# A change to a kernel

A Trainium2 kernel in raw Bass. Each change is traced through the code before it is run; then its result is given, and at the end why.

## The inputs

From the reference program:

~~~python
D_MODEL = 1024
BATCH = 1
SEQ = 1024
DEPTH = 1
DEC_BATCH = 1
DEC_SEQ = 64
PAST_LEN = 512
CHUNK = 64
D_LRU = 512
N_LRU_HEADS = 8
LRU_HEAD_DIM = D_LRU // N_LRU_HEADS
CONV_WIDTH = 4
LRU_C = 8.0
D_S5 = 512
S5_GROUP = 16
N_S5_GROUPS = D_S5 // S5_GROUP
S5_STATE = 64
D_MIX = D_LRU + D_S5
D_IN = 2 * D_LRU + D_S5
PEER_HEADS = 8
PEER_NKEYS = 128
PEER_EXPERTS = PEER_NKEYS * PEER_NKEYS
PEER_DQ = 256
PEER_TOPK = 16
PEER_BLOCK = 256
EPS = 1e-6
kernel_name = "hybrid_rglru_s5_peer_stream_step"
~~~

The reference program's inputs, by name, type and shape:

~~~text
x_prompt: float32 [1, 1024, 1024]
x_sample: float32 [1, 64, 1024]
cache_conv: float32 [1, 1, 3, 512]
state_lru: float32 [1, 1, 512]
state_s5_re: float32 [1, 1, 32, 64]
state_s5_im: float32 [1, 1, 32, 64]
c_prompt: float32 [1, 1024]
c_sample: float32 [1, 1024]
w_ada: float32 [1, 1024, 6144]
b_ada: float32 [1, 6144]
norm1: float32 [1, 1024]
norm2: float32 [1, 1024]
w_in: float32 [1, 1024, 1536]
conv_w: float32 [1, 4, 512]
conv_b: float32 [1, 512]
lru_wa: float32 [1, 8, 64, 64]
lru_ba: float32 [1, 512]
lru_wx: float32 [1, 8, 64, 64]
lru_bx: float32 [1, 512]
lru_lam: float32 [1, 512]
s5_a_re: float32 [1, 32, 64]
s5_a_im: float32 [1, 32, 64]
s5_log_dt: float32 [1, 32]
s5_b_re: float32 [1, 32, 64, 16]
s5_b_im: float32 [1, 32, 64, 16]
s5_c_re: float32 [1, 32, 16, 64]
s5_c_im: float32 [1, 32, 16, 64]
s5_d: float32 [1, 512]
s5_w_glu: float32 [1, 512, 512]
s5_b_glu: float32 [1, 512]
gn_lru: float32 [1, 512]
gn_s5: float32 [1, 512]
w_out: float32 [1, 1024, 1024]
peer_wq: float32 [1, 1024, 2048]
peer_keys: float32 [1, 8, 2, 128, 128]
peer_u: float32 [1, 16384, 1024]
peer_v: float32 [1, 16384, 1024]
norm_f: float32 [1024]
~~~

## The kernel

This version passes the check below. Parts that the changes do not touch are left out, as marked.

~~~python
from contextlib import ExitStack
import concourse.bass as bass
from concourse import mybir
F32 = mybir.dt.float32
F32R = mybir.dt.float32r
U32 = mybir.dt.uint32
ALU = mybir.AluOpType
ACT = mybir.ActivationFunctionType
AX = mybir.AxisListType
P = 128
DM = 1024
DK = DM // P
SEQ, DSEQ = 1024, 64
NT = SEQ + DSEQ
L = 8
NC, NCS = SEQ // L, DSEQ // L
# ... lines 17 to 24 left out
NTILE = 9
EPS = 1e-6
SLOTS = NC + 1 + NCS + 1
SFLAT = PAIRS * SLOTS
CHUNKS = [(0, 3, 384), (3, 3, 384), (6, 2, 320)]
NS = 4
NSC = NS * P
ND = NT - NSC
NB = ND // 64
DCHUNKS = [(0, 5, 320), (5, 4, 256)]
NROWS = P * P
STEPS = NS * P // 8
TWO_PI = 6.283185307179586
# ... lines 38 to 43 stand in the diff
for _n, _w in (("cT", 16), ("norm1", 8), ("norm2", 8), ("conv_w", 16), ("conv_b", 4), ("ba", 4), ("bx", 4),
               ("lam", 4), ("bglu", 4), ("gnl", 4), ("gns", 4), ("h0", 4), ("cache", 12), ("are", 16), ("aim", 16),
# ... lines 46 to 65 left out
WOUT, X1, MT, JUNK3 = (4416, 39200), 22272, 31488, 32512
# ... lines 67 to 69 left out
CAND, CW2, D1, D0 = 38016, 40320, 42624, 44928
TURN = (23296, 24320, 25344, 4608, 5632, 6656, 7680)
# ... lines 72 to 78 stand in the diff
        def sb(name, shape, dt=F32):
            return ctx.enter_context(nc.sbuf_tensor(name, shape, dt))
# ... lines 81 to 84 left out
        arena = sb("arena", [P, max(ARENA + NPACK, V01 + 4096)])
        def placed(name, off, n):
            return nc.alloc_sbuf_tensor_at(name, [P, n], F32, offset=base + 4 * off)
# ... lines 88 to 95 stand in the diff
        def rounded(name, off, n):
# ... lines 97 to 102 stand in the diff
        ys_buf, w1_buf = placed("ys", YS5, 4352), placed("w_out1", WOUT[1], 4096)
        w1_hi, w1_lo = rounded("w1_hi", W1H, 4096), rounded("w1_lo", WOUT[1], 4096)
        wo_hi, wo_lo = rounded("wo_hi", WOH, 4096), rounded("wo_lo", WOUT[0], 4096)
        prm = placed("prm", PRM, NPACK)
        ident = sb("ident", [P, P])
        ones = sb("ones", [P, 1])
        iota = sb("iota", [P, P])
        mcol = sb("mcol", [P, 48, 2])
        csil = sb("csil", [P, 16])
        a1 = sb("a1", [P, DK, 2])
        a2 = sb("a2", [P, DK, 2])
        s5c = sb("s5c", [P, 24, PAIRS])
        ssq = sb("ssq", [P, 4 * NTILE])
# ... lines 116 to 122 stand in the diff
        k0d = nc.dram_tensor("k0_dram", (GS, 4096), F32, kind="Internal").ap()
        yd = nc.dram_tensor("y_dram", (8, GS, 4, L, W1), F32, kind="Internal").ap()
        g2d = nc.dram_tensor("g2_dram", (P, DM), F32, kind="Internal").ap()
        x1d = nc.dram_tensor("x1_dram", (P, 9216), F32, kind="Internal").ap()
        def ar(off, n, parts=P):
            return arena[0:parts, off:off + n]
        def seg(buf, off, n, parts=P):
            return buf[0:parts, off:off + n]
# ... lines 131 to 152 left out
        def itc(a, b, n, k):
            return ar(ITR + ND * a, ND)[:, bass.ds(64 * b + n, k)]
        dots = s5c[:, 0:2, 0:8]
        acts = s5c[:, 2:4, 0:8]
        uvi = ar(UVI, 1024).bitcast(U32)
        def table_stored(eng, b):
            eng.wait_ge(s(f"table_out{b}"), 16 * ((P - 1 - b) // NTURN + 1))
# ... lines 160 to 166 stand in the diff
        S = {}
        def s(name):
            if name not in S:
                S[name] = sem(name)
            return S[name]
# ... lines 172 to 226 left out
        def modulated(eng, who, stage, dst, sc, sh):
            for q in range(3):
                for j in range(8):
# ... lines 230 to 232 left out
                    width, g = (512, 0) if q < 2 else (DSEQ, 1)
                    at = NT * j + 512 * q
                    out = dst[:, at:at + width] if dst is h2_buf else ar(dst + at, width)
                    if who == "act":
                        nc.scalar.activation(out, b[:, 0:width], ACT.Identity, bias=mcol[:, sh + j, g:g + 1],
                                scale=sc[:, j, g:g + 1]).then_inc(emptied["act"], 1)
# ... lines 239 to 242 left out
        def _(sp):
            def load(dst, src, name, n=16):
                sp.dma_start(dst, src).then_inc(s(name), n)
# ... lines 246 to 269 left out
            with nc.allow_non_contiguous_dma(reason="last rows of a channel-major buffer"):
                stage_emptied(sp, "z", 12)
                for m in range(ML):
                    sp.dma_start(O["conv_p"][:, m, :], ar(XAP + 1027 * m + 1024, 3)).then_inc(s("states_out"), 16)
                    sp.dma_start(O["conv_s"][:, m, :], ar(XAS + 67 * m + 64, 3)).then_inc(s("states_out"), 16)
            def load_mod(n):
                k, c0 = n % 8, 2048 + 2048 * (n // 8)
# ... lines 277 to 301 left out
            sp.dma_start(O["fin"], fin[:, :]).then_inc(s("states_out"), 16)
            stage_emptied(sp, "modT")
            for half in range(2):
                load((w1_buf if half else wo_buf)[:, :].rearrange("p (k n) -> p k n", k=4),
                     A["w_out"][512 * half:512 * half + 512].rearrange("(k p) n -> p k n", p=P), "w_out_in")
# ... lines 307 to 314 stand in the diff
            for t0, t1 in ((4, 7), (7, 8)):
                sp.wait_ge(s("x1_ready"), t1)
                sp.dma_start(x1d[:, 1024 * t0:1024 * t1], ar(X1 + 1024 * t0, 1024 * (t1 - t0))).then_inc(
                    s("x1_out"), 16)
            sp.wait_ge(s("x1_ready"), NTILE)
            sp.dma_start(x1d[0:DSEQ, 8192:9216], ar(X1 + 8192, 1024, DSEQ)).then_inc(s("x1_out"), 16)
            sp.wait_ge(s("x1_out"), 48)
            sp.wait_ge(s("xn2_ready"), NTILE)
# ... lines 323 to 330 left out
            def turn_table(i, first=False, last=False):
                for r in range(2 * TPH):
                    b = r % NTURN
                    sp.wait_ge(s("ut_moved"), 4 * TPH * i + 2 * r + 2)
                    sp.dma_start(u_table[bass.ds(2 * TPH * P * i + P * r, P), :], turn_buf[b][:, :]).then_inc(
# ... lines 336 to 376 left out
            def load_u(t, e):
                sp.wait_ge(s("s_bank_full"), 4 * t + 2 * e - 2)
                load(seg(u_in_buf, 1024 * e, 1024), A["ut"][bass.ds(2 * t + e, 1)].rearrange("t p n -> (t p) n"),
                     f"u_in{e}")
            def load_c(t, u):
                load(seg(c_in_buf, 1152 * u, 1152), coef[bass.ds(t, 1)].rearrange("t p b e n -> (t p) (b e n)"),
                     f"c_in{u}")
            def load_v(t, r):
                load(v_row_buf(r), A["vt"][bass.ds(t, 1)].rearrange("t p n -> (t p) n"), f"v_in{r}")
            def load_step(t, r, first=False):
# ... lines 387 to 396 stand in the diff
            for t in range(2):
# ... lines 398 to 400 left out
            load_u(2, 0)
            sp.wait_ge(s("w_weighed"), 4)
            sp.wait_ge(s("coef_rest"), 16)
            load_c(2, 0)
            load_u(2, 1)
            load_v(2, 2)
            load_step(3, 3, True)
            with sp.Fori(1, 16) as k:
# ... lines 409 to 425 stand in the diff
        def _(pool):
            nc.gpsimd.memset(ident[:, :], 0.0).then_inc(s("ident_zero"), 1)
# ... lines 428 to 478 left out
            def u_rest_of(t, e):
                o = 1024 * e
                pool.wait_ge(s(f"u_hi_ready{e}"), t + 1)
                nc.gpsimd.tensor_tensor(u_lo[:, o:o + 1024], seg(u_in_buf, o, 1024),
                                        u_hi[:, o:o + 1024].bitcast(F32), ALU.subtract).then_inc(
# ... lines 484 to 490 left out
            def gather(n, table, at):
                nc.gpsimd.indirect_dma_start(
                    out=slot(n), out_offset=None, in_=table,
                    in_offset=bass.IndirectOffsetOnAxis(ap=uvi[:, at:at + 1], axis=0)).then_inc(s(f"ring_in{n}"), 16)
            def u_row(g, p):
                if 8 * g + p >= 4:
                    pool.wait_ge(s("u_rows_done"), 8 * g + p - 3)
# ... lines 498 to 500 left out
            def v_row(g, p):
# ... lines 502 to 507 stand in the diff
            for g in range(STEPS + 1):
                for p in range(8):
                    if g < STEPS:
# ... lines 511 to 516 stand in the diff
            full = lambda ins: ins.then_inc(bank_full, 1)
# ... lines 518 to 538 left out
            def turn(stage, nd, src, srcs, ready):
                for q in range(3):
                    pe.wait_ge(s(ready), min(4 * q + 4, NTILE))
# ... lines 542 to 555 left out
            for t in range(NTILE):
                b = bank_for(pe, "us", t)
                c0, n = cols(t)
# ... lines 559 to 608 left out
            for m in range(ML):
                pe.wait_ge(s("xc_ready"), 2 * (m + 1))
                for gate, name in enumerate(("wa", "wx")):
                    for q in range(3):
                        b = bank_for(pe, "gate", 6 * m + 3 * gate + q)
                        width = CHUNKS[q][2]
# ... lines 615 to 620 left out
            for i in range(6):
                both = [(bank_for(pe, "y", 2 * i + e), y_groups(2 * i + e)) for e in range(2)]
                for b, groups in both:
                    for n, g in enumerate(groups):
                        mm(b[:, W1 * n:W1 * n + W1], tt[:, g, :], ut[:, g, :], start=n == 0, stop=False,
                           skip_group_check=True)
                ends = []
                for n in range(len(both[0][1])):
                    for r in range(2):
                        ends = []
                        for b, groups in both:
                            lo, pair = 64 * (groups[n] % 2), groups[n] // 2
                            ends.append(mm(b[:, W1 * n:W1 * n + W1], oc[r][lo:lo + 64, pair, GS:GS + P],
                                           st[r][lo:lo + 64, pair, 0:W1], start=False, stop=r == 1,
                                           skip_group_check=True))
# ... lines 636 to 662 left out
            def token_sums(half):
                for t in range(NTILE):
                    c0, n = cols(t)
# ... lines 666 to 689 left out
            for t in range(NTILE):
                c0, n = cols(t)
# ... lines 692 to 725 left out
            def query(hd, hb, i, c, q, of=0, tiles=(), first=False):
# ... lines 727 to 729 left out
                k0, nk, width = CHUNKS[q]
# ... lines 731 to 739 left out
            def key_scores(hd, c, first=False):
# ... lines 741 to 745 left out
                for t in range(NTILE):
                    c0, n = cols(t)
# ... lines 748 to 814 left out
            ph = [v[:, :].rearrange("p (k n) -> p k n", k=8) for v in (h_hi, h_lo)]
            def scores(t, j, first=False, b0=0):
                e, q = j // 2, j % 2
                c0, nb, width = DCHUNKS[q]
                w = [v[:, 1024 * e:1024 * e + 1024].rearrange("p (k n) -> p k n", k=8) for v in (u_hi, u_lo)]
# ... lines 820 to 840 stand in the diff
                g = 2 * k + (r // 2 - 1)
                for j in range(4):
                    scores(4 * k + r, j)
                    if u == 0 and j == 0:
# ... lines 845 to 850 stand in the diff
            for j in range(4):
                scores(0, j, True)
            for j in range(4):
                scores(1, j, True, b0=4)
# ... lines 855 to 858 left out
                    turn_step(k, r)
# ... lines 860 to 876 stand in the diff
            done = lambda ins: ins.then_inc(emptied["act"], 1)
            act.wait_ge(s("params_in"), 32)
            av(csil[:, :], par("cT"), ACT.Sigmoid).then_inc(s("csig_ready"), 1)
            av(s5c[:, 0, :], par("ldt"), ACT.Exp).then_inc(s("s5_dt_ready"), 1)
            act.wait_ge(s("s5_lrdt_ready"), 1)
            av(s5c[:, 3, :], s5c[:, 1, :], ACT.Exp).then_inc(s("s5_mag_ready"), 1)
            av(s5c[:, 4, :], s5c[:, 1, :], ACT.Exp, scale=float(L)).then_inc(s("s5_mag_ready"), 1)
            act.wait_ge(s("lam_steps"), 1)
            av(lrc[:, 4:8], lrc[:, 0:4], ACT.Exp, scale=-1.0).then_inc(s("lam_from_act"), 1)
            act.wait_ge(s("lam_steps"), 2)
            av(lrc[:, 12:16], lrc[:, 8:12], ACT.Ln).then_inc(s("lam_from_act"), 1)
            for f in range(2):
                act.wait_ge(s("phase_ready"), f + 1)
                av(s5c[:, 8 + 4 * f, :], s5c[:, 7 + 4 * f, :], ACT.Sin).then_inc(s("sin_ready"), 1)
                av(s5c[:, 9 + 4 * f, :], s5c[:, 7 + 4 * f, :], ACT.Sin, scale=0.5).then_inc(s("sin_ready"), 1)
# ... lines 892 to 894 left out
            act.wait_ge(s("x_in"), 32)
            for t in range(NTILE):
# ... lines 897 to 899 left out
                av(ar(JUNK0, 1024, n), ar(X0 + 1024 * t, 1024, n), ACT.Square, accum_out=ssq[0:n, t:t + 1]).then_inc(
                    s("ssq1"), 1)
            act.wait_ge(s("mean_squares_ready"), 2)
            av(ssq[:, 18:26], ssq[:, 9:17], ACT.Sqrt).then_inc(s("roots_ready"), 1)
            av(ssq[0:DSEQ, 26:27], ssq[0:DSEQ, 17:18], ACT.Sqrt).then_inc(s("roots_ready"), 1)
# ... lines 905 to 948 left out
            for m in range(ML):
                for gate, (dst, bias) in enumerate(((RG, "ba"), (IG, "bx"))):
                    for q in range(3):
                        b = filled(act, "gate", 6 * m + 3 * gate + q)
                        width = CHUNKS[q][2]
# ... lines 954 to 1035 left out
            def head_moves(h, first, last=False):
# ... lines 1037 to 1039 left out
                def q_move(c, q):
                    act.wait_ge(s("q_full"), 3 * (2 * h + c) + q + 1)
                    width = CHUNKS[q][2]
# ... lines 1043 to 1084 left out
            for a in range(3):
                for q in range(2):
                    act.wait_ge(s("picksT_full"), 2 * a + q + 1)
                    width = (512, DSEQ)[q]
# ... lines 1089 to 1092 left out
            def u_first(t, e, raw=None, first=False):
# ... lines 1094 to 1097 left out
                nc.scalar.copy(u_hi[:, 1024 * e:1024 * e + 1024],
                               seg(u_in_buf, 1024 * e, 1024) if raw is None else ar(raw, 1024)).then_inc(
                    s(f"u_hi_ready{e}"), 1)
            def first_rows(b, g):
# ... lines 1102 to 1107 left out
                av(rows, rows, ACT.Relu, scale=-1.0, bias=ones[:, :]).then_inc(s("i1_rows_ready"), 1)
            def move_block(b, buf, fresh=False, first=False, last=False):
# ... lines 1110 to 1115 left out
                for g in range(8):
                    act.wait_ge(s("c_full"), 8 * b + g + 1)
                    for half in range(2):
                        n0 = 8 * g + 4 * half
                        nc.scalar.copy(out[:, :, n0:n0 + 4],
                                       ps[2 * (g % 4) + half][:, :].rearrange("p (i n) -> p i n", n=4)).then_inc(
# ... lines 1122 to 1127 left out
            move_block(1, 1, fresh=True)
            with act.Fori(1, NB // 2) as i:
# ... lines 1130 to 1135 stand in the diff
                for j in range(4):
# ... lines 1137 to 1150 stand in the diff
                act.dma_start(*last_coefs(t0, t1)).then_inc(s(name), 16)
            act.wait_ge(s("c_moved"), 16 * NB)
            store_last(0, 2, "coef_first")
            act.wait_ge(s("s_bank_full"), 2)
            u_first(1, 0, U1P)
            act.wait_ge(s("coef_out1"), 16 * (NB // 2))
            for r in range(4):
                act_step(r, r, first=r == 0, early=True, b0=4 * (r == 1))
            with act.Fori(1, 15) as k:
                for r in range(4):
# ... lines 1161 to 1188 stand in the diff
        @block.vector
        def _(dve):
            V = nc.vector
            chain = [0]
            def link(ins):
                chain[0] += 1
                ins.then_inc(s("dve_chain"), 1)
                dve.wait_ge(s("dve_chain"), chain[0])
            def tt(o, a, b, op):
                return V.tensor_tensor(o, a, b, op)
            def ts(o, a, x, y, op0, op1=None):
                return V.tensor_scalar(o, a, x, y, op0, op1) if op1 is not None else V.tensor_scalar(o, a, x, None, op0)
            done = lambda ins: ins.then_inc(emptied["dve"], 1)
            C = lambda i: s5c[:, i, :]
# ... lines 1203 to 1210 left out
            ts(lrc[:, 8:12], lrc[:, 4:8], 1.0, None, ALU.add).then_inc(s("lam_steps"), 1)
# ... lines 1212 to 1224 left out
            for f in range(2):
                ph, t = C(7 + 4 * f), C(5)
# ... lines 1227 to 1451 left out
            for m in range(ML + 1):
                if m == 1:
                    dve.wait_ge(s("g2_out"), 16)
                    V.tensor_copy(w1_hi[:, :], w1_buf[:, :]).then_inc(s("wo_split"), 1)
                if m == 2:
                    dve.wait_ge(s("wo_split"), 3)
                    tt(w1_lo[:, :], w1_buf[:, :], w1_hi[:, :].bitcast(F32), ALU.subtract).then_inc(s("wo_split"), 1)
# ... lines 1459 to 1477 left out
            def normed(t):
                n = cols(t)[1]
                ts(ar(xn2_at(t), 1024, n), ar(X1 + 1024 * t, 1024, n), rms3[0:n, 20 + t:21 + t], None,
                   ALU.mult).then_inc(s("xn2_ready"), 1)
            def split_tile(t):
                c0, n = cols(t)
                part = lambda v: v[:, :].rearrange("p (k n) -> p k n", k=4)[:, :, c0:c0 + n]
                link(V.tensor_copy(part(ys_hi), part(ys_buf)))
# ... lines 1486 to 1492 stand in the diff
                    split_tile(t + 2)
                n, g = cols(t)[1], t // 8
                for nh in range(2):
                    m0, m1 = ar(MT + 512 * nh, 512, n), ar(X1 + 1024 * t + 512 * nh, 512, n)
# ... lines 1497 to 1509 left out
                if t == 5:
                    dve.wait_ge(s("ssq3"), 4)
                    ts(rms3[:, 10:14], rms3[:, 0:4], 1.0 / DM, EPS, ALU.mult, ALU.add).then_inc(
                        s("mean_squares_ready"), 1)
                if t == 6:
                    dve.wait_ge(s("roots_ready"), 5)
# ... lines 1516 to 1519 left out
            dve.wait_ge(s("ssq3"), NTILE)
            ts(rms3[:, 14:18], rms3[:, 4:8], 1.0 / DM, EPS, ALU.mult, ALU.add).then_inc(s("mean_squares_ready"), 1)
            ts(rms3[0:DSEQ, 18:19], rms3[0:DSEQ, 8:9], 1.0 / DM, EPS, ALU.mult, ALU.add).then_inc(
                s("mean_squares_ready"), 1)
            dve.wait_ge(s("roots_ready"), 7)
# ... lines 1525 to 1654 left out
            tt(h_lo[:, :].rearrange("p (k n) -> p k n", k=8),
               seg(h2_buf, 0, 8704).rearrange("p (k n) -> p k n", k=8)[:, :, NSC:NT],
               h_hi[:, :].rearrange("p (k n) -> p k n", k=8).bitcast(F32), ALU.subtract).then_inc(s("h_split"), 1)
# ... lines 1658 to 1678 left out
            dve.wait_ge(s("h_rows_ready"), 2 * NS)
            def dot(g, u, p):
                dve.wait_ge(s(f"ring_in{2 * (p % 4)}"), 32 * g + 16 * (p // 4) + 16)
                row = slot(2 * (p % 4))
                V.scalar_tensor_tensor(out=row, in0=row, scalar=1.0, in1=h_rows[:, bass.ds(1024 * tile_of[0], 1024)],
                                       op0=ALU.mult, op1=ALU.mult, accum_out=dots[:, u, p:p + 1]).then_inc(
                    s("u_rows_done"), 1)
            def weights_of(g, u):
                dve.wait_ge(s("acts_ready"), g + 1)
                tt(acts[:, u, :], acts[:, u, :], gates[:, bass.ds(8 * g, 8)], ALU.mult).then_inc(s("pick_weights"), 1)
# ... lines 1689 to 1706 stand in the diff
                dve.wait_ge(s(f"u_hi_ready{e}"), t + 1)
                tt(u_lo[:, o:o + 1024], seg(u_in_buf, o, 1024) if raw is None else ar(raw, 1024),
                   u_hi[:, o:o + 1024].bitcast(F32),
                   ALU.subtract).then_inc(s(f"u_lo_ready{e}"), 1)
            def weigh(k, r, j):
                t, u, e, (c0, nb, width) = 4 * k + r, r % 2, j // 2, DCHUNKS[j % 2]
                if j == 0:
                    dve.wait_ge(s(f"c_in{u}"), 32 * k + 16 * (r // 2) + 16)
                dve.wait_ge(s("s_gelu"), 4 * t + j + 1)
# ... lines 1716 to 1733 stand in the diff
                        u_rest(t + 1, 0)
            tile_of = [0, 0]
            for p in range(8):
                dot(0, 0, p)
                if p == 4:
                    u_rest(1, 0, U1P)
# ... lines 1740 to 1749 stand in the diff
                add_row(0, 0, p, True)
                if p > 3:
# ... lines 1752 to 1757 stand in the diff
            with dve.Fori(1, 4) as k:
                for r in range(4):
                    dve_step(k, r)
# ... lines 1761 to 1767 stand in the diff
            for r in range(4):
                dve_step(15, r, last=r == 3)
# ... lines 1770 to 1814 stand in the diff
                s("mean_squares_ready"), 1)
# ... lines 1816 to 1823 stand in the diff
_OUTS = {"yp": (P, L, DM), "ys": (DSEQ, DM), "conv_p": (P, ML, 3), "conv_s": (P, ML, 3), "fin": (P, 72)}
def kernel(**inputs):
# ... lines 1826 to 1867 left out
    A, O, arrays = {}, {}, {}
    for name, shape in _ROWS.items():
        arrays[f"in_{name}"] = np.ascontiguousarray(data[name])
        assert arrays[f"in_{name}"].shape == shape, (name, arrays[f"in_{name}"].shape)
        A[name] = nc.dram_tensor(f"in_{name}", shape, F32, kind="ExternalInput").ap()
    for name, shape in _OUTS.items():
        O[name] = nc.dram_tensor(f"out_{name}", shape, F32, kind="ExternalOutput").ap()
    trunk(nc, A, O)
    r = run(nc, [arrays], core_ids=[0]).results[0]
    yp = r["out_yp"].reshape(1, SEQ, DM)
    ys = r["out_ys"].reshape(L, NCS, DM).transpose(1, 0, 2).reshape(1, DSEQ, DM)
# ... lines 1879 to 1885 left out
~~~

## The check

Each version is built for the chip and then run in the instruction-level simulator with its race detector on. The run must end, and the outputs must be finite and agree with the reference within bounds. A version can fail by a data race, a semaphore race, a deadlock, NaN or inf, wrong values, a read of memory that it has not written, or a refusal by the build. The simulator fills memory that was never written with NaN and refuses most reads of bytes that still belong to an earlier tile.

## Change 1, to the kernel above

~~~diff
--- before.py
+++ after.py
@@ -38,6 +38,8 @@
 MAGIC = 12582912.0
 NEG = -3.0e38
 NLINK = 20
+BACK = {4: 0, 5: 2, 6: 4, 7: 6, 8: 0}
+LAST = (0, 1, 2, 4, 5, 3, 6, 7, 8)
 NCAND = 4 * 16 + 12 * 4
 PACK = {}
 _at = 0
@@ -72,7 +74,8 @@
 NTURN, TPH = 7, 14
 HHI, HLO, RING, UR, UH, YSP, GATE, UVI, HROW = 0, 4608, 9216, 17408, 19456, 21504, 25600, 26112, 27136
 PQ, CB, ITR = 9216, 31232, 23552
-V23, YB, WR, CBD, V01, U1P = 31232, 35328, 39936, 44544, 47616, 21504
+V23, YB, VH3, WH, WR, CBD, V01, U1P = 31232, 35328, 37888, 38912, 41216, 45824, 48128, 21504
+VH012, YF = 22528, (41216, 45824)
 XL, NF, JUNK4, G2L = 0, 17408, 18432, 19456
 def trunk(nc, A, O):
     with ExitStack() as ctx:
@@ -88,8 +91,10 @@
         h2_buf, wq_buf = placed("h2", H2T, 8704), placed("wq", WQ, 4096)
         turn_buf = [placed(f"u_turn{b}", at, 1024) for b, at in enumerate(TURN)]
         u_in_buf, c_in_buf = placed("u_raw", UR, 2048), placed("c_raw", CBD, 2304)
-        w_in_buf, y_sum_buf = placed("w", WR, 4608), placed("y_sum", YB, 4608)
-        ring_buf, h_rows, y_rows = placed("ring", RING, 8192), placed("h_rows", HROW, 4096), placed("y_rows", YSP, 4096)
+        w_in_buf, y_sum_buf = placed("w", WR, 4608), placed("y_sum", YB, 2560)
+        ring_buf, h_rows = placed("ring", RING, 8192), placed("h_rows", HROW, 4096)
+        y_rows = placed("y_rows", YSP, 1024)
+        v_bufs = [placed("v_rows01", V01, 4096), placed("v_rows23", V23, 4096)]
         gates = placed("gates", GATE, 512)
         x1_buf, norm_f_buf = placed("x1", XL, 9216), placed("norm_f", NF, 1024)
         square_buf, g2_buf = placed("square", JUNK4, 1024), placed("g2_row", G2L, 1024)
@@ -97,6 +102,10 @@
             return nc.alloc_sbuf_tensor_at(name, [P, n], F32R, offset=base + 4 * off)
         h_hi, h_lo = rounded("h_hi", HHI, 4608), rounded("h_lo", HLO, 4608)
         u_hi, u_lo = rounded("u_hi", UH, 2048), rounded("u_lo", UR, 2048)
+        v_hi = [rounded(f"v_hi{r}", VH012 + 1024 * r if r < 3 else VH3, 1024) for r in range(4)]
+        v_lo = [rounded(f"v_lo{r}", (V01 if r < 2 else V23) + 2048 * (r % 2), 1024) for r in range(4)]
+        w_hi = [rounded(f"w_hi{r}", WH + ND * ((r + 2) % 4), ND) for r in range(4)]
+        w_lo = [rounded(f"w_lo{r}", WR + 1152 * r, ND) for r in range(4)]
         yl_hi, yl_lo = rounded("yl_hi", YLH, 4352), rounded("yl_lo", YL, 4352)
         yl_buf, wo_buf = placed("yl", YL, 4352), placed("w_out0", WOUT[0], 4096)
         ys_hi, ys_lo = rounded("ys_hi", SQ[1], 4352), rounded("ys_lo", YS5, 4352)
@@ -116,7 +125,7 @@
         lrc = sb("lrc", [P, 24])
         fin = sb("fin", [P, 72])
         rms3 = sb("rms3", [P, 30])
-        rms4 = sb("rms4", [P, 30])
+        rms4 = rms3
         ps = [ctx.enter_context(nc.psum_tensor(f"ps{i}", [P, 512], F32)) for i in range(8)]
         coef = nc.dram_tensor("coef_dram", (64, P, NB, 2, 64), F32, kind="Internal").ap()
         u_table = nc.dram_tensor("u_table", (NROWS, DM), F32, kind="Internal").ap()
@@ -160,7 +169,11 @@
         def slot(n):
             return seg(ring_buf, 1024 * n, 1024)
         def v_row_buf(r):
-            return ar((V01 if r < 2 else V23) + 2048 * (r % 2), 2048)
+            return seg(v_bufs[r // 2], 2048 * (r % 2), 2048)
+        def y_tile(t):
+            return y_rows[:, :] if t == 0 else seg(h_rows, 1024 * (t - 1), 1024)
+        def y_full(d):
+            return ar(YF[d // 4] + ND * (d % 4), ND)
         def last_coefs(t0, t1):
             return (coef[t0:t1, :, NB - 1, :, :].rearrange("g p e n -> p g (e n)"),
                     ar(CB + P * t0, P * (t1 - t0)).rearrange("p (g n) -> p g n", n=P))
@@ -307,8 +320,8 @@
             stage_emptied(sp, "g1")
             sp.dma_start(g2d, ar(G2B, 1024)).then_inc(s("g2_out"), 16)
             sp.wait_ge(s("ys5_ready"), ML)
-            load(ar(X1, 8192).rearrange("p (k d) -> p k d", k=8), A["xp"], "x_again_in")
-            load(ar(X1 + 8192, 1024, DSEQ), A["xs"], "x_again_in")
+            load(ar(X1, 8192).rearrange("p (k d) -> p k d", k=8), A["xp"], "x_in")
+            load(ar(X1 + 8192, 1024, DSEQ), A["xs"], "x_in")
             sp.wait_ge(s("g2_out"), 16)
             sp.wait_ge(s("x1_ready"), 4)
             sp.dma_start(x1d[:, 0:4096], ar(X1, 4096)).then_inc(s("x1_first_out"), 16)
@@ -387,10 +400,13 @@
                 load_u(t, 0)
                 sp.wait_ge(s("w_weighed"), 4 * t - 4)
                 load_c(t, r % 2)
-                load_u(t, 1)
+                if r % 2 == 0:
+                    load_u(t, 1)
                 if not first:
                     sp.wait_ge(s("v_bank_full"), 8 * t - 8 * (r % 2) - 16)
                 load_v(t, r)
+                if r % 2:
+                    load_u(t, 1)
             sp.wait_ge(s("coef_out0"), 16 * (NB // 2))
             sp.wait_ge(s("coef_out1"), 16 * (NB // 2))
             sp.wait_ge(s("coef_first"), 16)
@@ -409,17 +425,18 @@
                 for r in range(4):
                     load_step(4 * k + r, r)
             sp.wait_ge(s("s_bank_full"), 4 * 64 - 2)
-            load(seg(g2_buf, 0, 1024), g2d, "g2_back")
-            load(seg(norm_f_buf, 0, 1024), A["norm_f"], "norm_f_in")
+            load(seg(g2_buf, 0, 1024), g2d, "g2_out")
+            load(seg(norm_f_buf, 0, 1024), A["norm_f"], "params_in")
             sp.wait_ge(s("s_bank_full"), 4 * 64)
             load(seg(x1_buf, 0, 3072), x1d[:, 0:3072], "x1_back")
             load(seg(x1_buf, 3072, 5120), x1d[:, 3072:8192], "v_in0")
             load(seg(x1_buf, 8192, 1024, DSEQ), x1d[0:DSEQ, 8192:9216], "v_in0")
-            for t in range(8):
-                sp.wait_ge(s("y_ready"), t + 1)
-                sp.dma_start(O["yp"][:, t, :], seg(x1_buf, 1024 * t, 1024)).then_inc(s("y_out"), 16)
-            sp.wait_ge(s("y_ready"), 9)
-            sp.dma_start(O["ys"], seg(x1_buf, 8192, 1024, DSEQ)).then_inc(s("y_out"), 16)
+            for i, t in enumerate(LAST):
+                sp.wait_ge(s("y_ready"), i + 1)
+                if t < 8:
+                    sp.dma_start(O["yp"][:, t, :], seg(x1_buf, 1024 * t, 1024)).then_inc(s("y_out"), 16)
+                else:
+                    sp.dma_start(O["ys"], seg(x1_buf, 8192, 1024, DSEQ)).then_inc(s("y_out"), 16)
             sp.wait_ge(s("y_out"), 16 * 9)
             sp.wait_ge(s("states_out"), 16 * 9)
         @block.gpsimd
@@ -502,6 +519,11 @@
                 if 8 * g + p >= 4:
                     pool.wait_ge(s("v_rows_done"), 8 * g + p - 3)
                 gather(2 * (p % 4) + 1, v_table, 16 * g + 8 + p)
+            def v_rest(t):
+                r = t % 4
+                pool.wait_ge(s("v_hi_ready"), t + 1)
+                nc.gpsimd.tensor_tensor(v_lo[r][:, :], v_row_buf(r)[:, 0:1024], v_hi[r][:, :].bitcast(F32),
+                                        ALU.subtract).then_inc(s("v_lo_ready"), 1)
             pool.wait_ge(s("indices_ready"), 1)
             for b in range(NTURN):
                 table_stored(pool, b)
@@ -511,6 +533,18 @@
                         u_row(g, p)
                     if g > 0:
                         v_row(g - 1, p)
+                    if g % 2 and p == 6:
+                        v_rest(g - 1)
+                    if g and g % 2 == 0 and p == 0:
+                        v_rest(g - 1)
+            pool.wait_ge(s("g2_out"), 32)
+            pool.wait_ge(s("x1_back"), 16)
+            for t in range(NS - 1):
+                pool.wait_ge(s("v_rows_done"), P * (t + 1))
+                x = seg(x1_buf, 1024 * t, 1024)
+                nc.gpsimd.tensor_tensor(y_tile(t), y_tile(t), g2_buf[:, :], ALU.mult).then_inc(s("x2_first"), 1)
+                pool.wait_ge(s("x2_first"), 2 * t + 1)
+                nc.gpsimd.tensor_tensor(x, y_tile(t), x, ALU.add).then_inc(s("x2_first"), 1)
         @block.tensor
         def _(pe):
             mm = nc.tensor.matmul
@@ -820,21 +854,28 @@
                 if q == 0:
                     pe.wait_ge(s(f"u_lo_ready{e}"), t + 1)
                 if not first:
-                    pe.wait_ge(s("s_gelu"), 4 * t + j - 3)
+                    pe.wait_ge(s("s_gelu"), 4 * t + j - 1)
                 for k in range(8):
                     for n, (a, b) in enumerate(parts):
-                        last = mm(ps[b0 + j][:, 0:width], w[a][:, k, :], ph[b][:, k, 64 * c0:64 * c0 + width],
+                        last = mm(ps[b0 + j if first else j % 2][:, 0:width], w[a][:, k, :], ph[b][:, k, 64 * c0:64 * c0 + width],
                                   start=k == 0 and n == 0, stop=k == 7 and n == 2)
                 last.then_inc(s("s_bank_full"), 1)
             def values(g, wp, m, first=False):
-                d, (c0, nb, width) = m // 2, DCHUNKS[m % 2]
-                if not (first and m < 4):
-                    pe.wait_ge(s("y_added"), 16 * g + m - 3)
-                for n in range(4):
-                    r, e = 2 * wp + n // 2, n % 2
-                    ow = 2304 * wp + 1152 * (n // 2) + ND * e + 64 * c0
-                    last = mm(ps[4 + m % 4][:, 0:width], v_row_buf(r)[:, 1024 * e + P * d:1024 * e + P * d + P],
-                              seg(w_in_buf, ow, width), start=n == 0, stop=n == 3)
+                d, q, (c0, nb, width) = m // 2, m % 2, DCHUNKS[m % 2]
+                if q == 0:
+                    out, begin = ps[2 + d % 2][:, 0:width], True
+                    if not (first and d < 2):
+                        pe.wait_ge(s("y_added"), 8 * g + d - 1)
+                else:
+                    out, begin = ps[4 + d // 2][:, width * (d % 2):width * (d % 2) + width], first and d % 2 == 0
+                for r in (2 * wp, 2 * wp + 1):
+                    for i, (v, w) in enumerate(((v_hi, w_hi), (v_lo, w_hi), (v_hi, w_lo))):
+                        mm(out, v[r][:, P * d:P * d + P], w[r][:, 64 * c0:64 * c0 + width],
+                           start=begin and r % 2 == 0 and i == 0, stop=False, skip_group_check=True)
+                for r in (2 * wp, 2 * wp + 1):
+                    last = mm(out, v_row_buf(r)[:, 1024 + P * d:1024 + P * d + P],
+                              seg(w_in_buf, 1152 * r + ND + 64 * c0, width), start=False, stop=r % 2 == 1,
+                              skip_group_check=True)
                 last.then_inc(s("v_bank_full"), 1)
             def turn_step(k, r, first=False):
                 wp, u = 1 - r // 2, r % 2
@@ -845,6 +886,8 @@
                         for n in range(2):
                             pe.wait_ge(s(f"v_in{2 * wp + n}"), 16 * k + 16 * (r // 2))
                         pe.wait_ge(s("w_weighed"), 16 * k + 8 * (r // 2))
+                        pe.wait_ge(s("v_lo_ready"), 4 * k + 2 * (r // 2))
+                        pe.wait_ge(s("w_lo_ready"), 8 * k + 4 * (r // 2))
                     for m in (8 * u + 2 * j, 8 * u + 2 * j + 1):
                         values(g, wp, m, first)
             pe.wait_ge(s("h_split"), 2)
@@ -860,17 +903,30 @@
             for n in range(2, 4):
                 pe.wait_ge(s(f"v_in{n}"), 16 * 16)
             pe.wait_ge(s("w_weighed"), 4 * 64)
-            for m in range(16):
-                values(31, 1, m)
-            pe.wait_ge(s("y_scaled"), 8)
-            for t in range(NS, NTILE):
+            pe.wait_ge(s("v_lo_ready"), 64)
+            pe.wait_ge(s("w_lo_ready"), 2 * 64)
+            def turn_back(t):
                 c0, n = cols(t)
-                if t >= NS + 4:
-                    pe.wait_ge(s("x2_done"), t - 3)
                 for d in range(8):
-                    last = nc.tensor.transpose(ps[2 * (t % 4) + d // 4][0:n, P * (d % 4):P * (d % 4) + P],
-                                               seg(y_sum_buf, ND * d + c0 - NSC, n), ident[:, :])
+                    last = nc.tensor.transpose(ps[BACK[t] + d // 4][0:n, P * (d % 4):P * (d % 4) + P],
+                                               y_full(d)[:, c0 - NSC:c0 - NSC + n], ident[:, :])
                 last.then_inc(s("yT_full"), 1)
+            for d in range(8):
+                values(31, 1, 2 * d)
+            for d in range(8):
+                values(31, 1, 2 * d + 1)
+                if d == 3:
+                    pe.wait_ge(s("s_gelu"), 4 * 64)
+                    pe.wait_ge(s("y_scaled"), 8)
+                    turn_back(4)
+                if d == 5:
+                    pe.wait_ge(s("y_added"), 8 * 32)
+                    turn_back(5)
+            pe.wait_ge(s("y_scaled"), 16)
+            turn_back(6)
+            turn_back(7)
+            pe.wait_ge(s("x2_done"), 1)
+            turn_back(8)
         @block.scalar
         def _(act):
             av = nc.scalar.activation
@@ -1130,6 +1186,14 @@
                 move_block(2 * i, 0)
                 move_block(2 * i + 1, 1)
             move_block(NB - 1, 0, last=True)
+            def v_first(t, r, half):
+                act.wait_ge(s(f"v_in{r}"), 4 * (t - r) + 16)
+                nc.scalar.copy(v_hi[r][:, :], v_row_buf(r)[:, 0:1024]).then_inc(s("v_hi_ready"), 1)
+            def w_first(t, r, q):
+                c0, nb, width = DCHUNKS[q]
+                act.wait_ge(s("w_weighed"), 4 * t + q + 1)
+                nc.scalar.copy(w_hi[r][:, 64 * c0:64 * c0 + width],
+                               seg(w_in_buf, 1152 * r + 64 * c0, width)).then_inc(s("w_hi_ready"), 1)
             def act_step(t, r, first=False, early=False, last=False, b0=0):
                 if r % 2 == 0 and not early:
                     act.wait_ge(s("v_bank_full"), 8 * t - 16)
@@ -1137,14 +1201,28 @@
                     c0, nb, width = DCHUNKS[j % 2]
                     o = 1152 * r + ND * (j // 2) + 64 * c0
                     act.wait_ge(s("s_bank_full"), 4 * t + j + 1)
-                    av(seg(w_in_buf, o, width), ps[b0 + j][:, 0:width], ACT.Gelu_apprx_tanh).then_inc(s("s_gelu"), 1)
+                    av(seg(w_in_buf, o, width), ps[b0 + j if early and r < 2 else j % 2][:, 0:width],
+                   ACT.Gelu_apprx_tanh).then_inc(s("s_gelu"), 1)
                     if j == 0 and not (early and r < 2):
                         u_first(t, 1)
+                    if j == 0 and r % 2 and not (early and r < 2):
+                        v_first(t - 1, r - 1, r // 2)
+                    if j == 1 and r % 2 and not (early and r < 2):
+                        v_first(t, r, r // 2)
                     if j == 3 and first:
                         act.wait_ge(s("s_bank_full"), 4)
                         u_first(1, 1, U1P + 1024)
+                    if j in (1, 2) and not (early and r < 2):
+                        w_first(t, r, j - 1)
                     if j == 2 and not (first or last):
                         u_first(t + 1, 0)
+                if early and r == 1:
+                    act.wait_ge(s("u_lo_ready1"), 2)
+                    v_first(0, 0, 0)
+                    v_first(1, 1, 0)
+                if early and r < 2:
+                    for q in range(2):
+                        w_first(t, r, q)
                 act.wait_ge(s("u_rows_done"), 8 * t + 8)
                 av(acts[:, r % 2, :], dots[:, r % 2, :], ACT.Gelu_apprx_tanh).then_inc(s("acts_ready"), 1)
             def store_last(t0, t1, name):
@@ -1161,28 +1239,39 @@
                     act_step(4 * k + r, r)
             for r in range(4):
                 act_step(60 + r, r, last=r == 3)
-            def square_of(t):
+            def square_of(i):
+                t = LAST[i]
                 n = cols(t)[1]
-                act.wait_ge(s("x2_done"), t + 1)
-                if t:
-                    act.wait_ge(s("ssq4"), t)
+                if i < 3:
+                    act.wait_ge(s("x2_first"), 2 * i + 2)
+                else:
+                    act.wait_ge(s("x2_done"), i - 2)
+                if i:
+                    act.wait_ge(s("ssq4"), i)
                 else:
                     act.wait_ge(s("ssq3"), NTILE)
                 av(seg(square_buf, 0, 1024, n), seg(x1_buf, 1024 * t, 1024, n), ACT.Square,
-                   accum_out=rms4[0:n, t:t + 1]).then_inc(s("ssq4"), 1)
+                   accum_out=rms4[0:n, i:i + 1]).then_inc(s("ssq4"), 1)
+            act.wait_ge(s("v_bank_full"), 16 * 31)
+            act.wait_ge(s("w_weighed"), 4 * 64)
             for d in range(8):
-                act.wait_ge(s("y_added"), 16 * 31 + 2 * d + 2)
-                for g, (c0, n) in enumerate(((0, SEQ - NSC), (SEQ - NSC, DSEQ))):
-                    y = seg(y_sum_buf, ND * d + c0, n)
-                    last = av(y, y, ACT.Identity, scale=mcol[:, 40 + d, g:g + 1])
+                act.wait_ge(s("y_added"), 8 * 31 + d + 1)
+                av(y_full(d)[:, 0:320], seg(y_sum_buf, 320 * d, 320), ACT.Identity,
+                   scale=mcol[:, 40 + d, 0:1]).then_inc(s("y_scaled"), 1)
+            for d in range(8):
+                act.wait_ge(s("v_bank_full"), 16 * 31 + 8 + 2 * (d // 2) + 2)
+                b = ps[4 + d // 2][:, 256 * (d % 2):256 * (d % 2) + 256]
+                for g, c0, c1 in ((0, 0, 192), (1, 192, 256)):
+                    last = av(y_full(d)[:, 320 + c0:320 + c1], b[:, c0:c1], ACT.Identity,
+                              scale=mcol[:, 40 + d, g:g + 1])
                 last.then_inc(s("y_scaled"), 1)
-                if 1 <= d < NS:
-                    square_of(d - 1)
-                if d == 5:
+                if d in (0, 1, 2):
+                    square_of(d)
+                if d == 4:
                     act.wait_ge(s("mean_squares_ready"), 8)
                     av(rms4[:, 20:23], rms4[:, 10:13], ACT.Sqrt).then_inc(s("roots_ready"), 1)
-            for t in range(NS - 1, NTILE):
-                square_of(t)
+            for i in range(3, NTILE):
+                square_of(i)
             act.wait_ge(s("mean_squares_ready"), 10)
             av(rms4[:, 23:28], rms4[:, 13:18], ACT.Sqrt).then_inc(s("roots_ready"), 1)
             av(rms4[0:DSEQ, 28:29], rms4[0:DSEQ, 18:19], ACT.Sqrt).then_inc(s("roots_ready"), 1)
@@ -1486,7 +1575,7 @@
                 tt(part(ys_lo), part(ys_buf), part(ys_hi).bitcast(F32), ALU.subtract).then_inc(s("yl_split"), 1)
             split_tile(0)
             split_tile(1)
-            dve.wait_ge(s("x_again_in"), 32)
+            dve.wait_ge(s("x_in"), 64)
             stage_emptied(dve, "g1")
             for t in range(NTILE):
                 if t + 2 < NTILE:
@@ -1689,18 +1778,20 @@
                 dve.wait_ge(s("pick_weights"), g + 1)
             def add_row(g, u, p, first=False):
                 dve.wait_ge(s(f"ring_in{2 * (p % 4) + 1}"), 32 * g + 16 * (p // 4) + 16)
-                if not (first and p == 0):
-                    dve.wait_ge(s("v_rows_done"), 8 * g + p)
-                y = y_rows[:, bass.ds(1024 * tile_of[1], 1024)]
+                y = y_tile(tile_of[1])
+                if first and p == 0:
+                    dve.wait_ge(s("u_rows_done"), P * tile_of[1] + 8)
+                    ts(y, slot(2 * (p % 4) + 1), acts[:, u, p:p + 1], None, ALU.mult).then_inc(s("v_rows_done"), 1)
+                    return
+                dve.wait_ge(s("v_rows_done"), 8 * g + p)
                 V.scalar_tensor_tensor(out=y, in0=slot(2 * (p % 4) + 1), scalar=acts[:, u, p:p + 1], in1=y,
                                        op0=ALU.mult, op1=ALU.add).then_inc(s("v_rows_done"), 1)
-            def add_up(t, m, first=False):
-                c0, nb, width = DCHUNKS[m % 2]
-                dve.wait_ge(s("v_bank_full"), 16 * t + m + 1)
+            def add_up(t, d, first=False, last=False):
+                dve.wait_ge(s("v_bank_full"), 16 * t + (d if last else 2 * d) + 1)
                 if not first:
-                    dve.wait_ge(s("y_added"), 16 * t + m - 15)
-                y = seg(y_sum_buf, ND * (m // 2) + 64 * c0, width)
-                v = ps[4 + m % 4][:, 0:width]
+                    dve.wait_ge(s("y_added"), 8 * t + d - 7)
+                y = seg(y_sum_buf, 320 * d, 320)
+                v = ps[2 + d % 2][:, 0:320]
                 (V.tensor_copy(y, v) if first else tt(y, v, y, ALU.add)).then_inc(s("y_added"), 1)
             def u_rest(t, e, raw=None):
                 o = 1024 * e
@@ -1716,18 +1807,26 @@
                 w = seg(w_in_buf, 1152 * r + ND * e + 64 * c0, width).rearrange("p (b n) -> p b n", n=64)
                 c = seg(c_in_buf, 1152 * u, 1152).rearrange("p (b e n) -> p b e n", b=NB, e=2)[:, c0:c0 + nb, e, :]
                 tt(w, w, c, ALU.mult).then_inc(s("w_weighed"), 1)
-            def dve_step(k, r, early=False, last=False):
+            def w_rest(k, r, q):
+                c0, nb, width = DCHUNKS[q]
+                dve.wait_ge(s("w_hi_ready"), 8 * k + 2 * r + q + 1)
+                tt(w_lo[r][:, 64 * c0:64 * c0 + width], seg(w_in_buf, 1152 * r + 64 * c0, width),
+                   w_hi[r][:, 64 * c0:64 * c0 + width].bitcast(F32), ALU.subtract).then_inc(s("w_lo_ready"), 1)
+            def dve_step(k, r, early=False, last=False, new_tile=False):
                 t, u = 4 * k + r, r % 2
                 g = 2 * k + (r // 2 - 1)
                 for j in range(4):
                     weigh(k, r, j)
                     if j == 0:
                         weights_of(t - 1, 1 - u)
+                    if j > 1:
+                        w_rest(k, r, j - 2)
                     for n in range(2):
                         p = 2 * j + n
                         dot(t, u, p)
-                        add_up(g, 8 * u + p, early)
-                        add_row(t - 1, 1 - u, p)
+                        if n == 0:
+                            add_up(g, 4 * u + j, early)
+                        add_row(t - 1, 1 - u, p, new_tile)
                     if j == 0:
                         u_rest(t, 1)
                     if j == 2 and not last:
@@ -1740,10 +1839,9 @@
             for j in range(4):
                 weigh(0, 0, j)
             u_rest(1, 1, U1P + 1024)
-            for e in range(2):
-                dve.wait_ge(s(f"u_lo_ready{e}"), 2)
-            V.memset(y_rows[:, :], 0.0).then_inc(s("y_clear"), 1)
-            dve.wait_ge(s("y_clear"), 1)
+            dve.wait_ge(s("u_lo_ready0"), 2)
+            for q in range(2):
+                w_rest(0, 0, q)
             weights_of(0, 0)
             for p in range(8):
                 dot(1, 1, p)
@@ -1752,6 +1850,8 @@
                     weigh(0, 1, p - 4)
                 if p == 6:
                     u_rest(2, 0)
+            for q in range(2):
+                w_rest(0, 1, q)
             dve.wait_ge(s("coef_rest"), 16)
             for r in range(2, 4):
                 dve_step(0, r, early=True)
@@ -1761,7 +1861,7 @@
             for s4 in range(1, NS):
                 for r in range(4):
                     tile_of = [s4, s4 if r else s4 - 1]
-                    dve_step(4 * s4, r)
+                    dve_step(4 * s4, r, new_tile=r == 1)
                 with dve.Fori(4 * s4 + 1, 4 * s4 + (4 if s4 < NS - 1 else 3)) as k:
                     for r in range(4):
                         dve_step(k, r)
@@ -1770,45 +1870,42 @@
             weights_of(63, 1)
             def sparse_sum(t):
                 dve.wait_ge(s("v_rows_done"), P * (t + 1))
-                y = seg(y_rows, 1024 * t, 1024)
+                y = y_tile(t)
                 link(tt(y, y, g2_buf[:, :], ALU.mult))
                 x = seg(x1_buf, 1024 * t, 1024)
                 tt(x, y, x, ALU.add).then_inc(s("x2_done"), 1)
-            def scaled_out(t):
+            def scaled_out(i):
+                t = LAST[i]
                 n = cols(t)[1]
                 x = seg(x1_buf, 1024 * t, 1024, n)
-                V.scalar_tensor_tensor(out=x, in0=x, scalar=rms4[0:n, 20 + t:21 + t], in1=seg(norm_f_buf, 0, 1024, n),
+                V.scalar_tensor_tensor(out=x, in0=x, scalar=rms4[0:n, 20 + i:21 + i], in1=seg(norm_f_buf, 0, 1024, n),
                                        op0=ALU.mult, op1=ALU.mult).then_inc(s("y_ready"), 1)
-            for m in range(16):
-                add_up(31, m)
-                if m == 3:
-                    dve.wait_ge(s("g2_back"), 16)
-                    dve.wait_ge(s("x1_back"), 16)
-                if m in (3, 5, 7):
-                    sparse_sum((m - 3) // 2)
-                if m >= 8:
-                    add_row(63, 1, m - 8)
-                if m == 10:
-                    dve.wait_ge(s("ssq4"), NS - 1)
-                    ts(rms4[:, 10:13], rms4[:, 0:3], 1.0 / DM, EPS, ALU.mult, ALU.add).then_inc(
-                        s("mean_squares_ready"), 1)
-                if m == 13:
-                    dve.wait_ge(s("roots_ready"), 8)
-                    link(V.reciprocal(rms4[:, 20:23], rms4[:, 20:23]))
-                    dve.wait_ge(s("norm_f_in"), 16)
-                if m >= 13:
-                    scaled_out(m - 13)
-            dve.wait_ge(s("v_in0"), 16 * 16 + 32)
-            sparse_sum(NS - 1)
-            for t in range(NS, NTILE):
+            def dense_sum(t):
                 n = cols(t)[1]
-                dve.wait_ge(s("yT_full"), t - NS + 1)
+                dve.wait_ge(s("yT_full"), (4, 5, 6, 7, 8).index(t) + 1)
                 for half in range(2):
                     x = seg(x1_buf, 1024 * t + 512 * half, 512, n)
-                    last = tt(x, ps[2 * (t % 4) + half][0:n, :], x, ALU.add)
+                    last = tt(x, ps[BACK[t] + half][0:n, :], x, ALU.add)
                     if half == 0:
                         link(last)
                 last.then_inc(s("x2_done"), 1)
+            for d in range(8):
+                add_up(31, d, last=True)
+                add_row(63, 1, d)
+            dve.wait_ge(s("ssq4"), 3)
+            ts(rms4[:, 10:13], rms4[:, 0:3], 1.0 / DM, EPS, ALU.mult, ALU.add).then_inc(s("mean_squares_ready"), 1)
+            dve.wait_ge(s("v_in0"), 16 * 16 + 32)
+            dense_sum(4)
+            dve.wait_ge(s("roots_ready"), 8)
+            link(V.reciprocal(rms4[:, 20:23], rms4[:, 20:23]))
+            dve.wait_ge(s("params_in"), 48)
+            for i in range(3):
+                scaled_out(i)
+            dense_sum(5)
+            dve.wait_ge(s("g2_out"), 32)
+            sparse_sum(NS - 1)
+            for t in (6, 7, 8):
+                dense_sum(t)
             dve.wait_ge(s("ssq4"), NTILE)
             ts(rms4[:, 13:18], rms4[:, 3:8], 1.0 / DM, EPS, ALU.mult, ALU.add).then_inc(s("mean_squares_ready"), 1)
             ts(rms4[0:DSEQ, 18:19], rms4[0:DSEQ, 8:9], 1.0 / DM, EPS, ALU.mult, ALU.add).then_inc(
@@ -1816,8 +1913,8 @@
             dve.wait_ge(s("roots_ready"), 10)
             link(V.reciprocal(rms4[:, 23:28], rms4[:, 23:28]))
             link(V.reciprocal(rms4[0:DSEQ, 28:29], rms4[0:DSEQ, 28:29]))
-            for t in range(NS - 1, NTILE):
-                scaled_out(t)
+            for i in range(3, NTILE):
+                scaled_out(i)
 _ROWS = {"pack": (P, NPACK), "b_ada": (2, 6 * DM), "ddiag": (GS, DL), "w_ada": (DM, 6 * DM), "xp": (P, L, DM),
          "xs": (DSEQ, DM), "w_in": (DM, DIN), "w_glu": (DL, DL), "w_out": (DM, DM), "keys": (P, 2048),
          "wq": (HEADS, P, 2048), "ut": (P, P, DM), "vt": (64, P, 2048), "norm_f": (P, DM)}
~~~

### Trace

1. Hunks in order.
 - Constants BACK and LAST.
 - Arena map: VH3 37888, WH 38912, WR 41216, CBD 45824, V01 48128, VH012 22528, YF.
 - `y_sum` shrinks to 2560 and `y_rows` to 1024; `v_bufs`, `v_hi/v_lo`, `w_hi/w_lo` are new; `rms4 = rms3`.
 - Helpers `y_tile` and `y_full`.
 - SP: `x_in`, `g2_out`, `params_in` reused; `load_u(t, 1)` moved on odd steps; outputs stored in LAST order.
 - Pool: `v_rest`, and the sums of tiles 0 to 2 on `x2_first`.
 - PE: scores in banks 0-1, even chunks in 2-3, odd chunks resident in 4-7; new tail.
 - ACT: `v_first`, `w_first`, scaling tail.
 - DVE: `w_rest`, 8 adds per group, `new_tile`, new tail.

2. Space. V01+4096 = 52224 words = 208896 bytes. Visible tensors: ident 512, ones 4, iota 512, mcol 384, csil 64, a1 64, a2 64, s5c 1536 (PAIRS 16), ssq 144, lrc 96, fin 288, rms3 120, which is 3788. The sum is 212684 against 224-16 KiB, about 208 KiB, in the Trainium skill's SBUF page. With 32-byte rounding it is about 212736. Lines 81 to 84 are not shown, so the small margin remains as a risk.

3. Arena edges. YB+2560 = 37888 = VH3; +1024 = WH; +4*576 = 41216 = WR; +4608 = CBD; +2304 = V01. VH012+3072 = 25600 = GATE. Among the map's intended in-place overlaps are `v_lo[r]` on the first half of v row r and `w_lo[r]` on the e=0 half of w row r. PE reads only the second halves raw, at 1024+P*d and 1152*r+ND.

4. Does new space hit earlier data? `last_coefs` spans CB..CB+8192 = 39424, covering VH3 and `w_hi[2]` at 38912. `w_hi[0]`, `w_hi[1]` sit at 40064 and 40640, beyond it. `w_first(2,2,0)` needs `w_weighed` 9, made by DVE only after `coef_rest` 16; `v_hi[3]` comes later still. U1P is 21504..23552 and overlaps `v_hi[0]`; ACT waits `u_lo_ready1` 2 before `v_first(0,0,0)`. DVE waits `u_lo_ready0` 2 before `y_tile(0)`. The TURN buffers near 23296 are stored before Pool gathers; the ACT wait follows DVE dots fed by those gathers. That chain closes it.

5. Start-up deadlock? Pool stops at g=1, p=6 for `v_hi_ready` 1. ACT step 1 needs `s_bank_full` 8 and `u_lo_ready1` 2, both before DVE's `dot(1,1,p)` loop, and then makes `v_first` 0 and 1. Its `w_first(1,1,0)` waits `w_weighed` 5, made at p=4. `w_rest(0,1,q)` waits 3 and 4, after that loop. No cycle.

6. Middle step, t=4k+r. ACT j=1 waits `w_weighed` 4t+1, from DVE j=0; DVE j=2 waits `w_hi_ready` 2t+1. DVE j=0 `add_up` needs values m=8u, issued after scores(t,0), which wait `s_gelu` 4t-1. PE at r=2 wants `v_lo_ready` 4k+2: `v_rest(4k+1)` runs at g=4k+2, p=0, after `u_rows_done` 8g-3, reached in the previous DVE step. `w_lo_ready` 8k+4 is also reached there. SP's odd-step order waits only on `v_bank_full` 8t-24, made earlier. It advances.

7. Do copies overwrite operands PE still reads? `v_hi[2]` is rewritten at step 4k+3 after `s_bank_full` 4t+1; its readers were in turn_step(k,0..1), ahead in PE's queue, and the skill's PSUM page says matmuls complete in program order. `v_hi[0]` at step 4k+1 follows turn_step(k-1,3). `w_hi` follows likewise. Reloading v row 0 waits `v_bank_full` 8t-16 = 32k-16, exactly group 2k-2 complete.

8. PSUM. Scores index 4t+j reuses the bank of index 4t+j-2, whose gelu gives count 4t+j-1: the written wait. Even chunks wait `y_added` 8g+d-1, the count after the bank's last reader. For g=0, banks 4-7 held scores of t=1; `w_weighed` 8 covers their gelus. Resident pair: d even starts with `start=True`, d odd has it False, so its cleared columns overwrite, in disjoint halves of 256. Later groups never start and bits stay set, as the Trainium skill's PSUM page describes; nothing else writes banks 4-7 until the tail. Even chunks start each group.

9. Is `y_tile` safe without the memset? At step 16*s4+1 `add_row` p=0 writes a product after `u_rows_done` 128*s4+8; dot p=0 has been issued, so at least 128*s4 old dots are done and h row s4-1 is free. Dots now read row s4 at 1024*s4, the sum sits at 1024*(s4-1). Step r=0 still uses the old tile. p=1 waits `v_rows_done` 8g+1, which includes the product.

10. Tail values. PE issues even m for d=0..7, so `add_up(last)` waits 496+d+1. Odd m follow; ACT waits 504+2*(d//2)+2, both halves of a bank, so no PE write meets its read. `y_full` takes w rows 0,1 and c_raw, after `v_bank_full` 496 and `w_weighed` 256; group 31 uses rows 2,3. Token columns 320+192 = 512 split prefix from step correctly.

11. Tail transposes. turn_back(4) uses columns 0..128 after `y_scaled` 8 and banks 0,1 after all gelus; t=5 banks 2,3 after `y_added` 256; t=6,7 after `y_scaled` 16; t=8 reuses 0,1 after `x2_done` 1, which is `dense_sum(4)`. ACT d=4 waits count 510, needing PE past turn_back(4), needing `s_gelu` 256 and `y_scaled` 8. DVE's `ssq4` 3 comes from ACT d=0..2 through Pool. No cycle.

12. Tail sums. `x2_first` reaches 2i+2 per tile, matching ACT. DVE order 4,5,3,6,7,8 gives `x2_done` 1..6, matching i-2 with LAST; `rms4` index i agrees in square, scale and output. Pool operands are all SBUF. x1 loads wait `s_bank_full` 256; g2 and norm_f overwrite only e=0 buffers after 254. `v_in0` 288 covers tiles 3 to 8. The rms3 values are consumed long before `rms4` writes.

13. Reused semaphores: `x_in` 32 then 64, `g2_out` 16 then 32, `params_in` 32 then 48; old waiters precede the new loads. That `params_in` ends at 32 depends on unseen loads, though ACT's wait fits. F32R matmuls pair only rounded operands; raw F32 ones pair with F32.

14. No fault is found. The riskiest new access is the resident accumulation in banks 4-7, closed by `w_weighed` 8 at the start and the paired `v_bank_full` waits at the end. Remaining doubt is the narrow SBUF margin and unseen early users. A pass is forecast.

Verdict before the run: it passes the check (chance of passing: 83 in 100).

### Result

The version passed the check. It also gave the right result on a Trainium2 chip.

## Why change 1 passed

A near version failed with a data race:

~~~text
PsumBankConflict: PSUM bank conflict (core 0): Activation READ(ps2) and the earlier PE WRITE(ps2) both use PSUM bank 2, partitions 0-31, and nothing orders them: the earlier instruction is PE instruction #3898 and engine Activation is only synchronized with PE instructions through #3890.
Prior Instruction I-9585 :  PE Matmult out=[dt.float32@ps2_set:[[512, 128], [1, 320]]] in=[dt.float32@w_60_set+1728:[[4608, 128], [1, 320]], dt.float32@v_rows01_65_set+3328:[[4096, 128], [1, 128]]] start_tensor_calc=False stop_tensor_calc=True tile_size=(128, 128) tile_position=(0, 0)  update:S[v_bank_full]++1
[cut]
~~~

From that version to this one:

~~~diff
--- before.py
+++ after.py
@@ -1202,5 +1202,6 @@
                     o = 1152 * r + ND * (j // 2) + 64 * c0
                     act.wait_ge(s("s_bank_full"), 4 * t + j + 1)
-                    av(seg(w_in_buf, o, width), ps[b0 + j][:, 0:width], ACT.Gelu_apprx_tanh).then_inc(s("s_gelu"), 1)
+                    av(seg(w_in_buf, o, width), ps[b0 + j if early and r < 2 else j % 2][:, 0:width],
+                   ACT.Gelu_apprx_tanh).then_inc(s("s_gelu"), 1)
                     if j == 0 and not (early and r < 2):
                         u_first(t, 1)
@@ -1259,5 +1260,5 @@
                    scale=mcol[:, 40 + d, 0:1]).then_inc(s("y_scaled"), 1)
             for d in range(8):
-                act.wait_ge(s("v_bank_full"), 16 * 31 + 8 + d + 1)
+                act.wait_ge(s("v_bank_full"), 16 * 31 + 8 + 2 * (d // 2) + 2)
                 b = ps[4 + d // 2][:, 256 * (d % 2):256 * (d % 2) + 256]
                 for g, c0, c1 in ((0, 0, 192), (1, 192, 256)):
~~~

The change shrinks the scores to a ring of two banks, `ps[b0 + j if first else j % 2]`, and gives banks 2 and 3 to the even value chunks, `ps[2 + d % 2]`. The easiest break is on the reading side. ACT must follow with `ps[b0 + j if early and r < 2 else j % 2]`; only the first two steps still use all eight banks.

The near version kept `ps[b0 + j]` there, so at j = 2 ACT read bank 2. Its message fits exactly. The offset 1728 = 1152 + 576 is w row 1, e = 1, and 3328 = 2048 + 1024 + 256 is v row 1, d = 2, so the write is the last of the eight matmuls of `values` with m = 4. These follow `scores(t, 2)`, and #3890 + 8 = #3898. ACT's wait on `s_bank_full` reaches only the score matmul. That gelu would also have read value sums instead of scores (not run).

With `j % 2`, the wait for `s_gelu` 4t + j - 1 protects each score bank.

The second differing line guards the tail. Two odd chunks share a bank, and the old count 504 + d + 1 let ACT read one half while PE could write the other. The new count 504 + 2*(d//2) + 2 waits for both. The near run stopped before showing this.

The message and the PSUM page agree: engines must be ordered per bank and 32-partition quadrant.

The trace in hindsight. The forecast was right. Steps 8 and 10 decide it. Step 10 names the tail wait and its reason. Step 8 proves the score-bank reuse through `s_gelu`, but never checks which bank ACT reads, which is the line the near version got wrong.

Step 6 is false in "waits only on `v_bank_full` 8t-24": an odd `load_step` also waits for `s_bank_full` 4t - 2 and 4t inside `load_u`, and for `w_weighed` 4t - 4. The step still advances.

Step 2 took PAIRS as 16 and rested on left-out lines, the arena bound among them; the pass settles that the build fits. The unseen `params_in` loads of step 13 caused no failure either.

To carry over. When a change remaps which PSUM banks a producer uses, check every consumer's bank index in each phase, start-up steps included. Where two chunks share a bank, check that the reader's count covers the writes to both.
